# A change to a kernel

A Trainium2 kernel in raw Bass for eight cores. Each change is traced through the code before it is run; then its result is given, and at the end why.

## The inputs

From the reference program:

~~~python
D_MODEL = 1024
BATCH = 1
SEQ = 2048
DEPTH = 1
HEAD_DIM = 64
W_A = D_MODEL // 4
W_B = D_MODEL // 2
W_C = D_MODEL // 4
NH_A = W_A // HEAD_DIM
NH_B = W_B // HEAD_DIM
NG_C = 4
G_C = W_C // NG_C
N_HEADS_TOTAL = NH_A + NH_B + W_C // HEAD_DIM
MIX_WIDTH = W_A + W_B + W_C
IN_COLS = 2 * W_A + 3 * W_B + W_C
CHUNK = 128
SB_BLOCK = 128
POOL_WINDOWS = (2, 4, 8, 16)
D_FF = ((8 * D_MODEL // 3) + 127) // 128 * 128
CONV_WIDTH = 3
EPS = 1e-6
kernel_name = "hybrid_sgu_stickbreak_pool_convffn"
_drawn_inputs = setup_inputs
def setup_inputs(seed: int = 0) -> dict:
    key = jax.random.key(seed)
    ks = jax.random.split(key, 16)
    f32 = jnp.float32
    def nrm(k, shape, scale):
        return jax.random.normal(k, shape, f32) * scale
    return {
        "x": nrm(ks[0], (BATCH, SEQ, D_MODEL), 1.0),
        "norm1_g": 1.0 + nrm(ks[1], (DEPTH, D_MODEL), 0.05),
        "w_in": nrm(ks[2], (DEPTH, D_MODEL, IN_COLS), D_MODEL ** -0.5),
        "sgu_norm_g": 1.0 + nrm(ks[3], (DEPTH, W_A), 0.05),
        "sgu_w": nrm(ks[4], (DEPTH, NH_A, CHUNK, CHUNK), 0.05),
        "sgu_b": 1.0 + nrm(ks[5], (DEPTH, NH_A, CHUNK), 0.05),
        "pool_w": nrm(ks[6], (DEPTH, NG_C, G_C, G_C), G_C ** -0.5),
        "pool_scale": 1.0 + nrm(ks[7], (DEPTH, W_C), 0.05),
        "mix_norm_g": 1.0 + nrm(ks[8], (DEPTH, MIX_WIDTH), 0.05),
        "w_o": nrm(ks[9], (DEPTH, MIX_WIDTH, D_MODEL), MIX_WIDTH ** -0.5),
        "norm2_g": 1.0 + nrm(ks[10], (DEPTH, D_MODEL), 0.05),
        "w_up": nrm(ks[11], (DEPTH, D_MODEL, 2 * D_FF), D_MODEL ** -0.5),
        "conv_w": nrm(ks[12], (DEPTH, CONV_WIDTH, 2 * D_FF), CONV_WIDTH ** -0.5),
        "conv_b": nrm(ks[13], (DEPTH, 2 * D_FF), 0.01),
        "w_down": nrm(ks[14], (DEPTH, D_FF, D_MODEL), D_FF ** -0.5),
        "final_g": 1.0 + nrm(ks[15], (D_MODEL,), 0.05),
    }
def setup_inputs(seed=0):
    import zlib
    import numpy as np
    out = dict(_drawn_inputs(seed))
    spreads = {}
    factors = {'sgu_norm_g': 8.0, 'sgu_b': 7.794, 'pool_scale': 3.039, 'conv_b': 8.0}
    for name, (base, spread) in spreads.items():
        noise = np.random.default_rng([zlib.crc32(name.encode()), seed]).standard_normal(out[name].shape)
        drawn = base * np.exp(spread * noise) if base else spread * noise
        out[name] = __import__('jax').numpy.asarray(drawn.astype(out[name].dtype))
    for name, factor in factors.items():
        out[name] = (out[name] * factor).astype(out[name].dtype)
    return out
~~~

## The kernel

This version passes the check below. Parts that the changes do not touch are left out, as marked.

~~~python
from contextlib import ExitStack
import concourse.bass as bass
from concourse import mybir
F32 = mybir.dt.float32
F32R = mybir.dt.float32r
BF16 = mybir.dt.bfloat16
ACT = mybir.ActivationFunctionType
ALU = mybir.AluOpType
AX_X = mybir.AxisListType.X
P = 128
NCORES = 8
S, D = 2048, 1024
KD = D // P
HD, NHB = 64, 8
HALO = 2
BW = HALO + P
NBLK = 2
OWN = NBLK * P
TOK = NBLK * BW
NHALO = NBLK * HALO
TW = 256
NT = S // TW
BPT = TW // P
PADW = 16
DFF = 2816
NF = DFF // P
EPS = 1e-6
QSCALE = HD ** -0.5
POOL_WINDOWS = (2, 4, 8, 16)
FRONT = HALO + PADW
PW = FRONT + P
FIRSTW = NBLK * PW
HALO_ROWS = NHB * NHALO
HALF = NT // 2
# ... lines 35 to 42 left out
RING = 3
NJOBS = 4 * NT
X_OWN, X_PREV = NT + 1, NT
SQ_TILES = (X_OWN, X_PREV, NT - 1)
EXTRAS = [("p", 0), ("p", 1), ("u", 0), ("u", 1), ("v", 0), ("v", 1)]
NUP = 4
W_Q, W_UP, W_CTX, W_K, W_V, W_END = 0, 8, 16, 20, 28, 36
WRING = 6
# ... lines 51 to 58 left out
GROUPS = [range(2 * g, 2 * g + 2) for g in range(KD // 2)]
SQRING = 4
XQ = 4
KQ = KD // XQ
def step_in_tile(n):
    for T in range(NT):
# ... lines 65 to 68 left out
    T, part = NT - 1 - J // 4, J % 4
    return (T, 2 * (J // 4) + part) if part < 2 else None
def v_job(J):
    T, part = NT - 1 - J // 4, J % 4
    return (T, part - 2, 2 * (J // 4) + part - 2) if part >= 2 else None
def half_jobs(n):
    T, s = step_in_tile(n)
    if not T:
        return []
    some = [[0, 1], [2, 3], [4, 5], [6], [7]][s] if T >= HALF else [s] if s < 8 else []
    return [(4 * (NT - T) + a // 2, a % 2) for a in some]
def job_before(n):
    for J, half in half_jobs(n - 1):
# ... lines 82 to 91 left out
    return next(n for n, (tile, heads) in enumerate(UNITS) if tile == T and (h in heads or heads == h))
def x_step(n):
    T, s = step_in_tile(n)
    return (T - 2, s) if T is not None and T >= 2 else (None, None)
def square_step(X, b):
    return (2 if X + 2 >= HALF else 3) if b else 0
def mean_step(X):
    return 2 if X + 2 >= HALF else 4
def weighed_in_bank(n):
    return UNITS[n][0] >= HALF
def last_step(n):
    return n - FIRST[0] if n >= FIRST[0] else None
def two(ap):
    return ap.rearrange("p (b t) -> p b t", b=NBLK)
# ... lines 106 to 117 left out
        mm = pe.matmul(out, sl, mh, start=False, stop=last and i == n - 1)
# ... lines 119 to 129 left out
def lay(nc, start, items):
    out = {}
    for name, shape, dt in items:
        out[name] = place(nc, name, start, shape, dt)
        start += words(shape, dt)
    return out, start
def starts(start, items):
    out = []
    for _, shape, dt in items:
# ... lines 139 to 141 left out
def memory(nc):
# ... lines 143 to 165 left out
    at = dict(zip((n for n, _, _ in attention), starts(a0, attention)))
# ... lines 167 to 171 left out
    t, _ = lay(nc, b0, prefix)
    m.update(t)
    pre = dict(zip((n for n, _, _ in prefix), starts(b0, prefix)))
    t, _ = lay(nc, at["k_t0"], [("wq_hi", [P, KD, NHB * HD], F32R), ("wq_lo", [P, KD, NHB * HD], F32R)])
    m.update(t)
    t, _ = lay(nc, at["k_t0"], [("wc_hi", [P, KD, 256], F32R), ("wc_lo", [P, KD, 256], F32R)])
    m.update(t)
    t, _ = lay(nc, pre["wv_hi"], [("wup_hi", [P, KD, 512], F32R), ("wup_lo", [P, KD, 512], F32R)])
    m.update(t)
# ... lines 181 to 193 stand in the diff
    m.update(t)
    y_sb0 = pers["y_sb"]
    t, last = lay(nc, y_sb0, [("up_raw_more", [P, 2, KD * P], F32)])
    m.update(t)
# ... lines 198 to 201 left out
    t, last = lay(nc, y_sb0, [("sum2", [P, 2, FIRSTW], F32), ("sum4", [P, FIRSTW], F32), ("window", [P, 2, TOK], F32), ("inv_count", [P, 2, TOK], F32)])
    m.update(t)
    assert last <= y_sb0 + words([P, NHB * TOK])
    t, _ = lay(nc, pers["y_stat"], [("tok_mean", [P, 2 * NT], F32)])
    m.update(t)
    t, last = lay(nc, pre["x_hi0"], [("v_pad", [P, 4, 4, P], F32)])
    m.update(t)
    t, _ = lay(nc, pers["rstd_own"], [("pool_w", [P, 2, P], F32)])
# ... lines 210 to 214 left out
    t, _ = lay(nc, starts(b0, up)[1] + 2 * words([P, KD * P]), [(f"wo_{a}{i}", [P, KD, P], F32R) for i in (5, 4) for a in ("hi", "lo")])
# ... lines 216 to 219 left out
    t, last = lay(nc, max(sgu0, pre["x_raw"]), [("sgu_w", [P, 4, P], F32), ("sgu_b", [P, 2, TOK], F32), ("s_b", [P, TOK], F32)])
    m.update(t)
    assert last <= pre["x_tok"]
    t, _ = lay(nc, late1, [("x2_sq", [P, SQRING, TOK], F32), ("x2_sum", [P, TOK], F32), ("rstd2", [P, TOK], F32),
                           ("x2_spread", [P, BPT, P], F32), ("x2_spread_halo", [HALO, NBLK, P], F32)])
    m.update(t)
    t, last = lay(nc, b0, [("y_t", [P, KD, TOK], F32), ("y_sq", [P, 2, 2, TOK], F32)])
    m.update(t)
    assert last <= starts(b0, up)[1]
    t, _ = lay(nc, gate0 - words([P, BPT * 8 * HD]) - words([HALO, NBLK * 8 * HD]), [("head_spread", [P, BPT, 8, HD], F32), ("head_spread_halo", [HALO, NBLK, 8, HD], F32)])
# ... lines 230 to 232 left out
    t, last = lay(nc, x1, [("wd_raw", [P, 2, NF * P], F32), ("wd_hi0", [P, NF, P], F32R), ("wd_lo0", [P, NF, P], F32R)])
    m.update(t)
    assert last <= b0
    t, last = lay(nc, pers["u"], [("z_c", [P, 4, OWN], F32)])
    m.update(t)
    assert last <= y_sb0
    t, _ = lay(nc, b0, [("wd_hi1", [P, NF, P], F32R), ("wd_lo1", [P, NF, P], F32R), ("y_out", [P, KD, OWN], F32)])
    m.update(t)
    return m
def build(nc, io):
    m = memory(nc)
    with ExitStack() as ctx:
        def sem(name):
            return ctx.enter_context(nc.semaphore(name))
# ... lines 247 to 251 left out
        y_acc, misc = bank("y_acc"), bank("misc")
        z_banks = z + turned
        wide_bc = [y_acc] + proj
        g_loaded, gains_loaded, at_loaded, w_loaded = sem("g_loaded"), sem("gains_loaded"), sem("at_loaded"), sems("w_loaded", WRING)
        xr_loaded = sems("xr_loaded", 2)
        table_ready, const_zero, const_ready, comb_ready, carry_ready, index_ready = (
# ... lines 258 to 264 stand in the diff
            sem(n) for n in ("q_done", "q32_done", "q_high", "q_split", "q_halo_zero", "q_halo_ready"))
        q_moved = sem("q_moved")
        job_done, k32_done, k_high, k_split, v_high, v_split = (sem(n) for n in ("job_done", "k32_done", "k_high", "k_split", "v_high", "v_split"))
        k_moved = sem("k_moved")
        scores_done, keep_done, gate_done, carry_in, scan_done, carried, weighted, here_ready = (
            sem(n) for n in ("scores_done", "keep_done", "gate_done", "carry_in", "scan_done", "carried", "weighted", "here_ready"))
        turned_done, att_high, att_split, av_done, y_added, y_folded = (
            sem(n) for n in ("turned_done", "att_high", "att_split", "av_done", "y_added", "y_folded"))
        count_loaded, sgug_loaded, mix_loaded, pw_loaded, vp_loaded, res_loaded = (
            sem("count_loaded"), sem("sgug_loaded"), sem("mix_loaded"), sem("pw_loaded"), sem("vp_loaded"), sem("res_loaded"))
        extra_done, pads_zero, taken = (sem(n) for n in ("extra_done", "pads_zero", "taken"))
        v_gelu, v_squared, v_summed, v_mean, v_pow, v_normed, v_scaled, u_gelu = (
            sem(n) for n in ("v_gelu", "v_squared", "v_summed", "v_mean", "v_pow", "v_normed", "v_scaled", "u_gelu"))
# ... lines 278 to 294 left out
        ones = m["ones"]
# ... lines 296 to 300 left out
        def x_low(X):
            return m["xo_lo"] if X == X_OWN else m[f"x_lo{x_slot(X)}"]
        def x_width(X):
            return FIRSTW if X == X_OWN else TW
# ... lines 305 to 311 stand in the diff
            return two((m["xo_hi"] if part == 0 else m["xo_lo"])[:, k, :])[:, :, PADW:PW]
        def v_tokens(c, k):
            if c < NBLK:
                cols = slice(c * PW + FRONT, (c + 1) * PW)
                return m["xo_hi"][:, k, cols], m["xo_lo"][:, k, cols]
            cols = slice((c - NBLK) * P, (c - NBLK + 1) * P)
# ... lines 318 to 382 left out
        def halo_att(r):
            heads = UNITS[r][1]
            some = m["att_halo"][:].rearrange("p a c (h b t) -> p (a c) h b t", h=NHB, b=NBLK)
# ... lines 386 to 388 left out
        def _(sp):
            def load_x(X, q):
                i = quarter(X, q)
                if i >= 2:
                    sp.wait_ge(xhi_done, i - 1)
                    sp.wait_ge(xlo_done, i - 1)
                    sp.wait_ge(xsq_done, min(i - 1, len(SQ_TILES) * XQ))
                src = io["x_first"][q] if X == X_OWN else io["x_prev"][q] if X == X_PREV else io["x_tiles"][X, q]
                sp.dma_start(m["x_raw"][:, q % 2, 0:KQ * x_width(X)], src).then_inc(xr_loaded[q % 2], 16)
            def load_tokens(X, b):
# ... lines 399 to 406 stand in the diff
                    sp.wait_ge(w_split, w - WRING + 1)
                sp.dma_start(m["w_raw"][:, w % WRING], io["w_first"][w]).then_inc(w_loaded[w % WRING], 16)
            def move_k(J):
                T, e = k_job(J)
                sp.wait_ge(k_split, e + 1)
                if T + 2 < NT:
                    sp.wait_ge(scores_done, LAST[T + 2] + 1)
                if T == NT - 1:
                    sp.wait_ge(q_done, 1)
                for odd in range(2):
                    for a in range(2):
                        dst = k_t[T % 2][a * HD:(a + 1) * HD, 4 * (J % 4):4 * (J % 4) + 4, :]
                        dst = dst.rearrange("p (j o) t -> p j o t", o=2)[:, :, odd].bitcast(F32)
                        src = m["k_tmp"][odd * HD:(odd + 1) * HD, a].rearrange("p (j t) -> p j t", j=2)
                        sp.dma_start(dst, src).then_inc(k_moved, 16)
            sp.dma_start(m["g1"][:], io["g1"]).then_inc(g_loaded, 16)
            for q in range(XQ):
                load_x(X_OWN, q)
                load_w(2 * q)
# ... lines 426 to 467 stand in the diff
            load_x(NT - 3, 1)
            load_tokens(NT - 3, 0)
            for n in range(FIRST[0] + 3):
                J = job_before(n)
                if J is not None and k_job(J):
                    move_k(J)
# ... lines 474 to 538 left out
        def _(pool):
# ... lines 540 to 559 left out
            def inverse_rms(X):
                pool.wait_ge(mean_done, X_OWN - X + 1)
                if X == X_OWN:
                    pool.tensor_tensor(m["front_stat"][:, 1], m["front_stat"][:, 0], m["minus_half"][0:FRONT, 0:NBLK], ALU.pow)
                pool.tensor_tensor(m["rcol"][:, rcols(X)], m["meansq"][:, rcols(X)], m["minus_half"][:, 0:2], ALU.pow).then_inc(pow_done, 1)
            def low_k(J):
                _, e = k_job(J)
                pool.wait_ge(k_high, e + 1)
                low = m["k_tmp"][:, 1]
                pool.tensor_tensor(low.bitcast(F32R), low, m["k_tmp"][:, 0], ALU.subtract).then_inc(k_split, 1)
            def bring_carry(n):
# ... lines 571 to 577 stand in the diff
                    pool.wait_ge(weighted, n - RING + 1)
                pool.tensor_copy(carry_col(n), carry_of(n)).then_inc(carry_in, 1)
            def weigh(n):
                r, w = rows(n), parts(n)
                pool.wait_ge(scan_done, n + 1)
                pool.tensor_copy(carry_of(n), m["keep"][0:r, n % RING, 0:w, 0]).then_inc(carried, 1)
# ... lines 584 to 588 left out
                pool.tensor_tensor(g, m["keep"][0:r, n % RING, 0:w, 1:TW + 1], g, ALU.mult).then_inc(weighted, 1)
# ... lines 590 to 604 left out
            def add_windows():
                for n, (out, a, b) in enumerate(window_steps):
                    if n:
                        pool.wait_ge(window_step, n)
                    else:
                        pool.wait_ge(taken, 2)
                    pool.tensor_tensor(out, a, b, ALU.add).then_inc(window_step, 1)
                pool.wait_ge(window_step, len(window_steps))
            def subtract_token():
                pool.wait_ge(count_loaded, 16)
                pool.tensor_tensor(window[:], window[:], m["inv_count"][:], ALU.mult).then_inc(window_mean, 1)
                pool.wait_ge(window_mean, 1)
                for j in range(2):
                    pool.tensor_tensor(own_cols(tok[:, j], 0), two(window[:, j]), own_cols(tok[:, j], 0), ALU.subtract).then_inc(pooled_done, 1)
# ... lines 619 to 621 left out
            def inverse_heads(g):
                cols, w = group_cols(g), 2 * len(GROUPS[g])
# ... lines 624 to 630 left out
            inverse_rms(X_OWN)
            for q in range(XQ):
                low_x(X_PREV, q)
# ... lines 634 to 652 stand in the diff
                    low_k(J)
                if n < NU:
# ... lines 655 to 658 left out
                if s is not None and s < XQ:
# ... lines 660 to 665 stand in the diff
                if n == FIRST[1]:
# ... lines 667 to 679 left out
            def sum_squares(dc, squared, summed, cols):
                pool.wait_ge(squared, dc + 1)
                sq, total = m["x2_sq"][:, dc % SQRING, cols], m["x2_sum"][:, cols]
# ... lines 683 to 707 left out
        def _(act):
            def high_w(w):
                act.wait_ge(w_loaded[w % WRING], 16 * (w // WRING + 1))
                if w == W_CTX:
# ... lines 712 to 718 stand in the diff
                        k = 2 * (w - W_CTX) + a
                        high = act.activation(w_home(w, 0)[:, a], raw[:, a], ACT.Copy, scale=m["g1"][:, k:k + 1])
                    high.then_inc(w_high, 1)
                else:
                    k = w % KD if w < W_CTX else (w - W_K) % KD
                    act.activation(w_home(w, 0), m["w_raw"][:, w % WRING], ACT.Copy, scale=m["g1"][:, k:k + 1]).then_inc(w_high, 1)
            def high_x(X, q):
                i = quarter(X, q)
                act.wait_ge(xr_loaded[q % 2], 16 * (i // 2 + 1))
                if X == NT - 2:
                    act.wait_ge(extra_done, len(EXTRAS))
                if X + 2 < NT:
                    act.wait_ge(job_done, 4 * (NT - 2 - X))
                act.activation(x_high(X)[:, q * KQ:(q + 1) * KQ, 0:x_width(X)], x_raw(X, q), ACT.Copy).then_inc(xhi_done, 1)
# ... lines 733 to 740 stand in the diff
                act.wait_ge(tok_loaded, 16 * (i + 1))
                act.activation(m["x_tok"][:], m["x_tok"][:], ACT.Square, scale=D ** -0.5,
                               accum_out=m["tok_mean"][:, 2 * X + b:2 * X + b + 1]).then_inc(tok_squared, 1)
            def keep_own():
                act.wait_ge(bc_done, 1)
                act.activation(m["rstd_own"][:], misc[:, 512 - FIRSTW:512], ACT.Copy).then_inc(own_done, 1)
            def keep_rms(X):
                act.wait_ge(bc_done, X_OWN - X)
                if X < NT - 2:
                    act.wait_ge(k32_done, 2 * (NT - 2 - X))
                act.activation(m["rstd_bc"][:, X % 2], misc[:, 256:512], ACT.Copy).then_inc(rbc_done, 1)
            def high_k(J):
                _, e = k_job(J)
                act.wait_ge(k32_done, e + 1)
                act.activation(m["k_tmp"][:, 0].bitcast(F32R), m["k_tmp"][:, 1], ACT.Copy).then_inc(k_high, 1)
            def high_v(J):
# ... lines 757 to 764 stand in the diff
                    act.wait_ge(av_done, sums_before(FIRST[T + 1]))
                act.activation(v_t[T % 2][:, b, :, 0, :], job_bank(J)[:].rearrange("p (h e) -> p h e", h=NHB), ACT.Copy,
                               scale=m["rcol"][:, 2 * T + b:2 * T + b + 1]).then_inc(v_high, 1)
            def gates(n):
                r, w = rows(n), parts(n)
# ... lines 770 to 776 stand in the diff
                zz = z[n % 2][0:r, 0:w * TW].rearrange("p (b t) -> p b t", b=w)
                act.activation(m["keep"][0:r, n % RING, 0:w, 0:TW], zz, ACT.Sigmoid, scale=-1.0).then_inc(keep_done, 1)
# ... lines 779 to 784 left out
            def high_att(r):
                T, heads = UNITS[r]
                act.wait_ge(turned_done, r + 1)
                if heads:
# ... lines 789 to 791 left out
                    act.activation(halo, halo_att(r), ACT.Copy)
                    act.activation(att_columns(r, 0, slice(HALO, BW)), turned[r % 2][:].rearrange("p (c t) -> p c t", t=P), ACT.Copy).then_inc(att_high, 1)
                else:
# ... lines 795 to 803 stand in the diff
            for q in range(XQ):
                high_x(X_OWN, q)
# ... lines 806 to 853 stand in the diff
            def scale_c():
                act.wait_ge(gains_loaded, 80)
                for j in range(2):
                    act.wait_ge(pool_done, j + 1)
                    act.activation(m["y_t"][:, 6 + j], proj[j][:, 0:TOK], ACT.Copy, scale=m["pool_scale"][:, j:j + 1]).then_inc(yc_done, 1)
# ... lines 859 to 863 left out
            def high_o(dc):
# ... lines 865 to 869 left out
                act.activation(wo_hi[dc % WORING][:], m["wo_raw"][:, dc % 2].rearrange("p (k d) -> p k d", k=KD), ACT.Copy).then_inc(wo_high, 1)
            def high_y(at):
                c = ORDER[at]
                act.wait_ge(y_normed, at + 1)
                act.activation(m["y_hi"][:, c], m["y_t"][:, c], ACT.Copy, scale=m["g_mix"][:, c:c + 1]).then_inc(y_high, 1)
            for n in range(NU + AV_LAG):
# ... lines 876 to 883 stand in the diff
                        high_k(J)
# ... lines 885 to 891 left out
                if s is not None and s < XQ:
                    high_x(X, s)
                for b in range(BPT):
# ... lines 895 to 901 stand in the diff
                    act.wait_ge(yc_done, 2)
# ... lines 903 to 991 left out
        def _(dve):
            def low_w(w):
                dve.wait_ge(w_high, w + 1)
                if W_CTX <= w < W_K:
                    raw = m["w_raw"][:, w % WRING].rearrange("p (a n) -> p a n", a=2)
                    for a in range(2):
                        k = 2 * (w - W_CTX) + a
                        low = dve.scalar_tensor_tensor(out=w_home(w, 1)[:, a], in0=raw[:, a], scalar=m["g1"][:, k:k + 1], in1=w_home(w, 0)[:, a].bitcast(F32),
                                                       op0=ALU.mult, op1=ALU.subtract)
                    low.then_inc(w_split, 1)
                else:
# ... lines 1003 to 1014 stand in the diff
                    dve.wait_ge(table_ready, 1)
                    dve.tensor_scalar(m["front_stat"][:, 0], misc[0:FRONT, 4:8:2], 1.0 / D, EPS, ALU.mult, ALU.add)
                dve.tensor_scalar(m["meansq"][:, rcols(X)], misc[:, 0:4:2], 1.0 / D, EPS, ALU.mult, ALU.add).then_inc(mean_done, 1)
            def mean_tokens(X):
                dve.wait_ge(tok_squared, token_block(X, 1) + 1)
                dve.tensor_scalar(m["meansq"][:, rcols(X)], m["tok_mean"][:, rcols(X)], 1.0, EPS, ALU.mult, ALU.add).then_inc(mean_done, 1)
            def spread_rms(X):
                dve.wait_ge(pow_done, X_OWN - X + 1)
                if X < X_OWN:
                    dve.wait_ge(bc_done, max(X_OWN - 1 - X, 1))
                if X == X_OWN:
                    dve.tensor_copy(m["spread"][0:FRONT, BPT:BPT + NBLK], m["front_stat"][:, 1].unsqueeze(2).to_broadcast([FRONT, NBLK, P]))
                dve.tensor_copy(m["spread"][:, 0:BPT], m["rcol"][:, rcols(X)].unsqueeze(2).to_broadcast([P, BPT, P])).then_inc(spread_done, 1)
            def scale_k(J):
                T, e = k_job(J)
                dve.wait_ge(job_done, J + 1)
                dve.wait_ge(rbc_done, NT - T)
                if e:
                    dve.wait_ge(k_moved, 64 * e)
                dve.tensor_tensor(m["k_tmp"][:, 1].rearrange("p (j t) -> p j t", j=2), proj[J % 2][:].rearrange("p (j t) -> p j t", j=2),
                                  m["rstd_bc"][:, T % 2].unsqueeze(1).to_broadcast([P, 2, TW]), ALU.mult).then_inc(k32_done, 1)
# ... lines 1036 to 1102 left out
            def take(kind, j):
                out = extra_bank[kind, j]
                dve.wait_ge(extra_done, EXTRAS.index((kind, j)) + 1)
                if kind == "u":
                    dve.tensor_tensor(two(m["u"][:, j]), two(out[:, 0:TOK]), two(m["rstd_own"][:])[:, :, PADW:PW], ALU.mult).then_inc(taken, 1)
                elif kind == "p":
# ... lines 1109 to 1175 stand in the diff
                dve.tensor_copy(dst, src.bitcast(F32)).then_inc(q_halo_ready, 1)
# ... lines 1177 to 1184 stand in the diff
                dve.tensor_reduce(m["v_stat"][:, 0], m["v_sq"][:].rearrange("p b (h e) -> p (b h) e", h=4), AX_X, ALU.add).then_inc(v_summed, 1)
                dve.wait_ge(v_summed, 1)
                dve.tensor_scalar(m["v_stat"][:, 1], m["v_stat"][:, 0], 1.0 / HD, EPS, ALU.mult, ALU.add).then_inc(v_mean, 1)
            def norm_v():
                dve.wait_ge(v_pow, 1)
                dve.tensor_tensor(vh, vh, m["v_stat"][:, 2].unsqueeze(2).to_broadcast([P, 16, HD]), ALU.mult).then_inc(v_normed, 1)
# ... lines 1191 to 1194 left out
            def head_means(g):
                cols = group_cols(g)
# ... lines 1197 to 1200 left out
            def spread_heads(g):
                cols, w = group_cols(g), 2 * len(GROUPS[g])
# ... lines 1203 to 1226 left out
            def low_o(dc):
                dve.wait_ge(wo_high, dc + 1)
                dve.tensor_tensor(wo_lo[dc % WORING][:], m["wo_raw"][:, dc % 2].rearrange("p (k d) -> p k d", k=KD),
                                  wo_hi[dc % WORING][:].bitcast(F32), ALU.subtract).then_inc(wo_split, 1)
            for n in range(NU + AV_LAG):
                if n == AV_LAG:
# ... lines 1233 to 1240 stand in the diff
                if n < NU:
                    scan(n)
# ... lines 1243 to 1246 left out
                J = job_before(n)
# ... lines 1248 to 1257 left out
                    square_means_v()
                if n == 2:
# ... lines 1260 to 1267 stand in the diff
                    gate_a(1)
                if step in (7, 8):
# ... lines 1270 to 1389 left out
        def _(pe):
# ... lines 1391 to 1397 left out
            def project(J, half):
# ... lines 1399 to 1407 left out
                else:
                    b, kh = J % 4 - 2, KD // 2
                    ts = slice(b * P, (b + 1) * P)
                    mm = split_products(pe, proj[J % 2][:], [(xh[:, k, ts], xl[:, k, ts], m["wv_hi"][:, k], m["wv_lo"][:, k])
                                                             for k in range(half * kh, (half + 1) * kh)], first=half == 0, last=half == 1)
                if half == 1:
# ... lines 1414 to 1429 stand in the diff
                own = two(misc[:, 512 - FIRSTW:512])
                for b in range(NBLK):
                    pe.transpose(own[:, b, 0:FRONT], m["spread"][0:FRONT, BPT + b], ident[0:FRONT, 0:FRONT])
                    mm = pe.transpose(own[:, b, FRONT:PW], m["spread"][:, b], ident[:])
                mm.then_inc(bc_done, 1)
            def turn_rms(X):
                pe.wait_ge(spread_done, X_OWN - X)
                pe.wait_ge(own_done, 1)
                if X < NT - 1:
                    pe.wait_ge(rbc_done, NT - 1 - X)
                for b in range(BPT):
                    mm = pe.transpose(misc[:, 256 + b * P:256 + (b + 1) * P], m["spread"][:, b], ident[:])
                mm.then_inc(bc_done, 1)
            def scores(n):
# ... lines 1444 to 1450 stand in the diff
                    else:
                        pe.wait_ge(gate_done, n - 1)
# ... lines 1453 to 1499 left out
            for k in range(KD):
                pe.wait_ge(xlo_done, k // KQ + 1)
                pe.wait_ge(w_split, k + 1)
                for j in range(4):
                    cs = slice(j * P, (j + 1) * P)
# ... lines 1505 to 1510 stand in the diff
                out = extra_bank[kind, j]
                if kind == "p":
# ... lines 1513 to 1526 stand in the diff
                mm = project_up("u", 1, k)
            mm.then_inc(extra_done, 1)
# ... lines 1529 to 1540 left out
            sum_x(X_PREV)
            project_context(1)
            xh, xl = x_high(NT - 1), x_low(NT - 1)
# ... lines 1544 to 1550 stand in the diff
                        pe.wait_ge(taken, j // 2 + 1)
                    cs = slice(j * P, (j + 1) * P)
                    mm = split_products(pe, job_bank(j // 2)[:, j % 2 * TW:(j % 2 + 1) * TW],
                                        [(m["wk_hi"][:, k, cs], m["wk_lo"][:, k, cs], xh[:, k], xl[:, k])],
# ... lines 1555 to 1564 stand in the diff
                            pe.wait_ge(taken, 3)
                        else:
# ... lines 1567 to 1644 left out
            for n in range(NU + AV_LAG):
# ... lines 1646 to 1652 left out
                sums = sums_of(n - AV_LAG) if n >= AV_LAG else []
                if sums:
# ... lines 1655 to 1664 stand in the diff
                    project(*halves[0])
                if len(sums) > 1:
# ... lines 1667 to 1772 left out
        half = slice(g % 2 * HD, g % 2 * HD + HD)
# ... lines 1774 to 1803 left out
        before = np.maximum(np.concatenate([np.arange(b - HALO, b + P) for b in begin]).astype(np.float32) + 1, 1)
        at = np.full((P, 2, NT), -1.0, np.float32)
        for T in range(NT):
# ... lines 1807 to 1820 left out
    io = {n: nc.dram_tensor(f"in_{n}", v.shape, F32, kind="ExternalInput").ap() for n, v in {**shared, **own[0]}.items()}
# ... lines 1822 to 1828 left out
~~~

## The check

Each version is built for the chip and then run in the instruction-level simulator with its race detector on. The run must end, and the outputs must be finite and agree with the reference within bounds. A version can fail by a data race, a semaphore race, a deadlock, NaN or inf, wrong values, a read of memory that it has not written, or a refusal by the build. The simulator fills memory that was never written with NaN and refuses most reads of bytes that still belong to an earlier tile. The race detector takes semaphore waits and drains, with what follows from them, as order. Queue order serves between TensorE's matmuls and transposes, except in the row-tile case below; on another engine it does not order a compute instruction's write after an earlier compute instruction's read, whatever the distance. It also counts as data races, when nothing orders them, two engines on one PSUM bank and 32-partition quadrant, reads included; two matmuls from different row tiles of one tiling mode into one bank and quadrant; and two Pool instructions in which different Q7 cores both read or both write the same 16 partitions, the cores being counted from each operand's start partition. A wait on an engine's compute instruction covers its earlier compute instructions. Most reads of SBUF or PSUM bytes last written under another tensor's name are refused, padding included.

## Change 1, to the kernel above

~~~diff
--- before.py
+++ after.py
@@ -181,13 +181,13 @@
     t, last = lay(nc, pre["wk_hi"], [("xo_hi", [P, KD, FIRSTW], F32R), ("xo_lo", [P, KD, FIRSTW], F32R), ("xo_sq", [P, KD, FIRSTW], F32)])
     m.update(t)
     assert last <= pre["wv_hi"]
-    t, _ = lay(nc, at["v_t1"], [("x_sq", [P, KD, TW], F32)])
+    t, _ = lay(nc, at["v_t1"], [("xp_sq", [P, KD, TW], F32)])
+    m.update(t)
+    t, _ = lay(nc, at["k_t1"], [("xk_sq", [P, KD, TW], F32)])
     m.update(t)
     t, _ = lay(nc, at["v_t0"], [("v_sq", [P, 4, 256], F32)])
     m.update(t)
-    t, _ = lay(nc, pre["x_tok"], [("x_sum", [P, FIRSTW], F32)])
-    m.update(t)
-    t, last = lay(nc, at["keep"], [("w_raw", [P, WRING, NHB * HD], F32), ("q_tmp", [P, 4, 2, TOK], F32)])
+    t, last = lay(nc, at["keep"], [("w_raw", [P, WRING, NHB * HD], F32), ("q_tmp", [P, 4, TOK], F32)])
     m.update(t)
     assert last <= b0
     t, _ = lay(nc, at["k_t1"], [("y_hi", [P, KD, TOK], F32R), ("y_lo", [P, KD, TOK], F32R)])
@@ -258,7 +258,7 @@
             sem(n) for n in ("table_ready", "const_zero", "const_ready", "comb_ready", "carry_ready", "index_ready"))
         tok_loaded, tok_squared = sem("tok_loaded"), sem("tok_squared")
         w_high, w_split = sem("w_high"), sem("w_split")
-        xhi_done, xlo_done, xsq_done, x_summed = (sem(n) for n in ("xhi_done", "xlo_done", "xsq_done", "x_summed"))
+        xhi_done, xlo_done, xsq_done = (sem(n) for n in ("xhi_done", "xlo_done", "xsq_done"))
         stat_done, mean_done, pow_done, spread_done, bc_done, rbc_done, own_done = (
             sem(n) for n in ("stat_done", "mean_done", "pow_done", "spread_done", "bc_done", "rbc_done", "own_done"))
         q_done, q32_done, q_high, q_split, q_halo_zero, q_halo_ready = (
@@ -305,7 +305,7 @@
         def x_raw(X, q):
             return m["x_raw"][:, q % 2, 0:KQ * x_width(X)].rearrange("p (k t) -> p k t", k=KQ)
         def x_squares(X):
-            return m["xo_sq"] if X == X_OWN else m["x_sq"]
+            return m["xo_sq"] if X == X_OWN else m["xp_sq"] if X == X_PREV else m["xk_sq"]
         def quarter(X, q):
             return XQ * (X_OWN - X) + q
         def x_own(part, k):
@@ -399,8 +399,6 @@
                 i = token_block(X, b)
                 if i:
                     sp.wait_ge(tok_squared, i)
-                else:
-                    sp.wait_ge(stat_done, len(SQ_TILES))
                 sp.dma_start(m["x_tok"][:], io["x_tokens"][X, b]).then_inc(tok_loaded, 16)
             def load_w(w):
                 if w >= WRING:
@@ -426,42 +424,35 @@
                 load_w(2 * q + 1)
             for w in range(W_UP, W_CTX):
                 load_w(w)
-            load_x(X_PREV, 0)
-            load_x(X_PREV, 1)
-            load_w(W_CTX)
-            load_w(W_CTX + 1)
-            load_x(X_PREV, 2)
-            load_x(X_PREV, 3)
-            load_w(W_CTX + 2)
-            load_w(W_CTX + 3)
+            for half in range(2):
+                load_x(X_PREV, 2 * half)
+                load_x(X_PREV, 2 * half + 1)
+                load_w(W_CTX + 2 * half)
+                load_w(W_CTX + 2 * half + 1)
             sp.dma_start(m["inv_count"][:], io["inv_count"]).then_inc(count_loaded, 16)
             load_x(NT - 1, 0)
             load_x(NT - 1, 1)
-            load_w(W_K)
-            load_w(W_K + 1)
+            sp.wait_ge(q_split, 2)
+            for odd in range(2):
+                rs, other = slice(odd * HD, (odd + 1) * HD), slice((1 - odd) * HD, (2 - odd) * HD)
+                src, dst = (m["q_t"][some].rearrange("p (j o) a t -> p o j (a t)", o=2)[:, odd].bitcast(F32) for some in (rs, other))
+                sp.dma_start(dst, src).then_inc(q_moved, 16)
+            for w in range(W_K, W_K + 4):
+                load_w(w)
             load_x(NT - 1, 2)
             load_x(NT - 1, 3)
-            for w in range(W_K + 2, W_V):
+            for w in range(W_K + 4, W_END):
                 load_w(w)
             sp.dma_start(m["query_at"][:], io["query_at"]).then_inc(at_loaded, 16)
-            sp.dma_start(m["sgu_g"][:], io["sgu_g"].to_broadcast([P, 256])).then_inc(sgug_loaded, 16)
-            sp.wait_ge(q_split, 1)
-            for odd in range(2):
-                for half in range(2):
-                    dst = m["q_t"][half * HD:(half + 1) * HD].rearrange("p (j o) a t -> p o j (a t)", o=2)[:, odd].bitcast(F32)
-                    sp.dma_start(dst, m["q_tmp"][odd * HD:(odd + 1) * HD].rearrange("p j a t -> p j (a t)")).then_inc(q_moved, 16)
-            for w in range(W_V, W_V + 4):
-                load_w(w)
             load_x(NT - 2, 0)
             load_x(NT - 2, 1)
-            for w in range(W_V + 4, W_END):
-                load_w(w)
             move_k(0)
-            move_k(1)
             load_x(NT - 2, 2)
             load_x(NT - 2, 3)
+            move_k(1)
             load_tokens(NT - 2, 0)
             load_tokens(NT - 2, 1)
+            sp.dma_start(m["sgu_g"][:], io["sgu_g"].to_broadcast([P, 256])).then_inc(sgug_loaded, 16)
             for n, src in (("g2", "g2"), ("g_mix", "g_mix"), ("g_final", "g_final"), ("conv", "conv"), ("pool_scale", "pool_scale")):
                 sp.dma_start(m[n][:], io[src]).then_inc(gains_loaded, 16)
             load_x(NT - 3, 0)
@@ -571,7 +562,7 @@
                 if n == 0:
                     pool.wait_ge(carry_ready, 1)
                     pool.wait_ge(w_split, W_END)
-                    pool.wait_ge(q_moved, 64)
+                    pool.wait_ge(q_moved, 32)
                 if carry_from(n):
                     pool.wait_ge(carried, carry_from(n))
                 if n >= RING:
@@ -634,19 +625,18 @@
             for q in range(XQ):
                 low_x(NT - 1, q)
                 if q == 1:
+                    add_windows()
+                    subtract_token()
                     inverse_rms(X_PREV)
-            add_windows()
-            subtract_token()
             inverse_rms(NT - 1)
-            low_k(0)
             low_x(NT - 2, 0)
             low_x(NT - 2, 1)
-            low_k(1)
+            low_k(0)
             low_x(NT - 2, 2)
             low_x(NT - 2, 3)
+            low_k(1)
             bring_carry(0)
             bring_carry(1)
-            inverse_rms(NT - 2)
             for n in range(NU + AV_LAG):
                 J = job_before(n)
                 if J is not None and k_job(J):
@@ -660,6 +650,8 @@
                     low_x(X, s)
                 if X is not None and s == mean_step(X):
                     inverse_rms(X)
+                if n == 0:
+                    inverse_rms(NT - 2)
                 if n == 1:
                     pool.wait_ge(v_mean, 1)
                     pool.tensor_tensor(m["v_stat"][:, 2], m["v_stat"][:, 1], m["minus_half"][:, 0:16], ALU.pow).then_inc(v_pow, 1)
@@ -712,7 +704,6 @@
                     act.wait_ge(q_done, 1)
                 if w == W_K:
                     act.wait_ge(extra_done, NUP + 1)
-                    act.wait_ge(x_summed, 1)
                 if W_CTX <= w < W_K:
                     raw = m["w_raw"][:, w % WRING].rearrange("p (a n) -> p a n", a=2)
                     for a in range(2):
@@ -733,8 +724,6 @@
             def square_x(X, q):
                 if X == X_PREV:
                     act.wait_ge(q_done, 1)
-                if X == NT - 1:
-                    act.wait_ge(x_summed, 2)
                 act.activation(x_squares(X)[:, q * KQ:(q + 1) * KQ], x_raw(X, q), ACT.Square).then_inc(xsq_done, 1)
             def square_tokens(X, b):
                 i = token_block(X, b)
@@ -757,8 +746,6 @@
                 T, b, e = v_job(J)
                 act.wait_ge(job_done, J + 1)
                 act.wait_ge(pow_done, X_OWN - T + 1)
-                if T == NT - 1:
-                    act.wait_ge(x_summed, len(SQ_TILES))
                 if T == NT - 2:
                     act.wait_ge(v_summed, 1)
                 if T + 2 < NT:
@@ -770,7 +757,7 @@
                 act.wait_ge(scores_done, n + 1)
                 if n == 0:
                     act.wait_ge(w_split, W_END)
-                    act.wait_ge(q_moved, 64)
+                    act.wait_ge(q_moved, 32)
                 if n >= RING:
                     act.wait_ge(weighted, n - RING + 1)
                     act.wait_ge(carried, n - RING + 1)
@@ -795,9 +782,10 @@
                     if r:
                         act.wait_ge(att_high, r)
                     act.activation(m["att_halo"][:, 0], turned[r % 2][:, 0:BPT * HALO_ROWS].rearrange("p (c q) -> p c q", c=BPT), ACT.Copy).then_inc(att_high, 1)
-            def high_q():
+            def high_q(odd):
                 act.wait_ge(q32_done, 4)
-                act.activation(m["q_tmp"][:, :, 0].bitcast(F32R), m["q_tmp"][:, :, 1], ACT.Copy).then_inc(q_high, 1)
+                rs = slice(odd * HD, (odd + 1) * HD)
+                act.activation(m["q_t"][rs].rearrange("p (j o) a t -> p o j a t", o=2)[:, odd, :, 0], m["q_tmp"][rs], ACT.Copy).then_inc(q_high, 1)
             act.wait_ge(const_ready, 1)
             act.activation(m["front_stat"][:, 0], ones[0:FRONT, 0:NBLK], ACT.Copy).then_inc(table_ready, 1)
             act.wait_ge(g_loaded, 16)
@@ -806,48 +794,49 @@
                 high_w(2 * q)
                 high_w(2 * q + 1)
                 square_x(X_OWN, q)
-            for w in range(W_UP, W_UP + 6):
+            for w in range(W_UP, W_CTX):
                 high_w(w)
+            for q in range(2):
+                high_x(X_PREV, q)
+                square_x(X_PREV, q)
             keep_own()
-            for w in range(W_UP + 6, W_CTX):
+            high_w(W_CTX)
+            high_w(W_CTX + 1)
+            high_q(0)
+            high_q(1)
+            for q in range(2, XQ):
+                high_x(X_PREV, q)
+                square_x(X_PREV, q)
+            high_w(W_CTX + 2)
+            high_w(W_CTX + 3)
+            for q in range(2):
+                high_x(NT - 1, q)
+                square_x(NT - 1, q)
+            for w in range(W_K, W_K + 4):
                 high_w(w)
-            high_q()
-            for half in range(2):
-                for q in range(2 * half, 2 * half + 2):
-                    high_x(X_PREV, q)
-                    square_x(X_PREV, q)
-                for w in range(2 * half, 2 * half + 2):
-                    high_w(W_CTX + w)
-            for half in range(2):
-                for q in range(2 * half, 2 * half + 2):
-                    high_x(NT - 1, q)
-                    square_x(NT - 1, q)
-                for w in range(2 * half, 2 * half + 2):
-                    high_w(W_K + w)
-            for w in range(W_K + 4, W_V):
+            for q in range(2, XQ):
+                high_x(NT - 1, q)
+                square_x(NT - 1, q)
+            for w in range(W_K + 4, W_V + 2):
                 high_w(w)
             keep_rms(NT - 1)
-            for w in range(W_V, W_V + 4):
+            for w in range(W_V + 2, W_V + 6):
                 high_w(w)
-            high_k(0)
             high_x(NT - 2, 0)
             high_x(NT - 2, 1)
-            high_w(W_V + 4)
-            high_w(W_V + 5)
-            high_k(1)
+            high_k(0)
             high_w(W_V + 6)
             high_w(W_V + 7)
             high_x(NT - 2, 2)
             high_x(NT - 2, 3)
+            high_k(1)
             act.wait_ge(taken, len(EXTRAS) + 2)
             act.activation(m["u"][:], m["u"][:], ACT.Gelu).then_inc(u_gelu, 1)
             act.activation(m["v"][:], m["v"][:], ACT.Gelu).then_inc(v_gelu, 1)
-            square_tokens(NT - 2, 0)
+            act.wait_ge(v_gelu, 1)
+            act.activation(m["v_sq"][:], m["v"][:], ACT.Square).then_inc(v_squared, 1)
             high_v(2)
             high_v(3)
-            square_tokens(NT - 2, 1)
-            act.wait_ge(v_gelu, 1)
-            act.activation(m["v_sq"][:], m["v"][:], ACT.Square).then_inc(v_squared, 1)
             def copy_b(j):
                 act.wait_ge(yb_done, j + 1)
                 act.activation(m["y_t"][:, 2 + j], proj[j % 2][:, 0:TOK], ACT.Copy).then_inc(yb_copied, 1)
@@ -876,8 +865,8 @@
                 if n < NU:
                     gates(n)
                 X, s = x_step(n)
-                if X is not None and s == mean_step(X) + 2:
-                    keep_rms(X)
+                if n == 1:
+                    keep_rms(NT - 2)
                 J = job_before(n)
                 if J is not None:
                     if k_job(J):
@@ -895,7 +884,10 @@
                     if X is not None and s == square_step(X, b):
                         square_tokens(X, b)
                 if n == 0:
-                    keep_rms(NT - 2)
+                    square_tokens(NT - 2, 0)
+                    square_tokens(NT - 2, 1)
+                if X is not None and s == mean_step(X) + 2:
+                    keep_rms(X)
                 if step == 5:
                     scale_c()
                 if step == 6:
@@ -1003,12 +995,6 @@
                     k = w % KD if w < W_CTX else (w - W_K) % KD
                     dve.scalar_tensor_tensor(out=w_home(w, 1), in0=m["w_raw"][:, w % WRING], scalar=m["g1"][:, k:k + 1], in1=w_home(w, 0).bitcast(F32),
                                              op0=ALU.mult, op1=ALU.subtract).then_inc(w_split, 1)
-            def sum_squares_x(X):
-                i = SQ_TILES.index(X)
-                dve.wait_ge(xsq_done, XQ * (i + 1))
-                if i:
-                    dve.wait_ge(stat_done, i)
-                dve.tensor_reduce(m["x_sum"][:, 0:x_width(X)], x_squares(X)[:].rearrange("p k t -> p t k"), AX_X, ALU.add).then_inc(x_summed, 1)
             def mean_rms(X):
                 dve.wait_ge(stat_done, SQ_TILES.index(X) + 1)
                 if X == X_OWN:
@@ -1109,67 +1095,62 @@
                     dve.tensor_tensor(m["p_t"][:, j], out[:, 0:FIRSTW], m["rstd_own"][:], ALU.mult).then_inc(taken, 1)
                 else:
                     X = X_OWN if j == 0 else X_PREV
+                    dve.wait_ge(pow_done, j + 1)
                     for b in range(2):
                         dve.tensor_scalar(m["v"][:, 2 * j + b], out[:, b * 256:(b + 1) * 256], m["rcol"][:, 2 * X + b:2 * X + b + 1], None, ALU.mult).then_inc(taken, 1)
             def scale_q(j):
                 dve.wait_ge(own_done, 1)
                 dve.wait_ge(q_done, 1)
-                dve.scalar_tensor_tensor(out=two(m["q_tmp"][:, j, 1]), in0=two(z_banks[j][:, 0:TOK]), scalar=QSCALE, in1=two(m["rstd_own"][:])[:, :, PADW:PW],
+                dve.scalar_tensor_tensor(out=two(m["q_tmp"][:, j]), in0=two(z_banks[j][:, 0:TOK]), scalar=QSCALE, in1=two(m["rstd_own"][:])[:, :, PADW:PW],
                                          op0=ALU.mult, op1=ALU.mult).then_inc(q32_done, 1)
-            def low_q():
-                dve.wait_ge(q_high, 1)
-                low = m["q_tmp"][:, :, 1]
-                dve.tensor_tensor(low.bitcast(F32R), low, m["q_tmp"][:, :, 0], ALU.subtract).then_inc(q_split, 1)
-            for w in range(W_Q, W_UP):
+            def low_q(odd):
+                dve.wait_ge(q_high, odd + 1)
+                rs = slice(odd * HD, (odd + 1) * HD)
+                q = m["q_t"][rs].rearrange("p (j o) a t -> p o j a t", o=2)[:, odd]
+                dve.tensor_tensor(q[:, :, 1], m["q_tmp"][rs], q[:, :, 0].bitcast(F32), ALU.subtract).then_inc(q_split, 1)
+            for w in range(W_Q, W_UP + 6):
                 low_w(w)
-            sum_squares_x(X_OWN)
-            low_w(W_UP)
-            low_w(W_UP + 1)
             mean_rms(X_OWN)
-            low_w(W_UP + 2)
+            low_w(W_UP + 6)
+            low_w(W_UP + 7)
             spread_rms(X_OWN)
-            for w in range(W_UP + 3, W_UP + 6):
-                low_w(w)
             for j in range(4):
                 scale_q(j)
-            low_w(W_UP + 6)
-            low_w(W_UP + 7)
-            low_q()
-            for w in range(W_CTX, W_K):
-                low_w(w)
-            sum_squares_x(X_PREV)
+            low_w(W_CTX)
+            low_w(W_CTX + 1)
+            low_q(0)
+            low_q(1)
             take("p", 0)
             take("p", 1)
             take("u", 0)
+            low_w(W_CTX + 2)
+            low_w(W_CTX + 3)
             take("u", 1)
-            mean_rms(X_PREV)
-            sum_squares_x(NT - 1)
-            for w in range(W_K, W_K + 4):
-                low_w(w)
-            take("v", 0)
-            mean_rms(NT - 1)
-            low_w(W_K + 4)
-            low_w(W_K + 5)
-            spread_rms(NT - 1)
-            low_w(W_K + 6)
-            low_w(W_K + 7)
-            take("v", 1)
             dve.wait_ge(const_ready, 5)
             dve.wait_ge(const_zero, 3)
             for half in range(2):
                 rs = slice(half * HD, (half + 1) * HD)
                 for e in range(2):
                     dve.tensor_copy(m["comb"][rs, e, e * HD:(e + 1) * HD], ident[rs, rs]).then_inc(comb_ready, 1)
-            for w in range(W_V, W_V + 4):
+            take("v", 0)
+            mean_rms(X_PREV)
+            for w in range(W_K, W_K + 4):
+                low_w(w)
+            take("v", 1)
+            for w in range(W_K + 4, W_K + 6):
+                low_w(w)
+            mean_rms(NT - 1)
+            low_w(W_K + 6)
+            low_w(W_K + 7)
+            spread_rms(NT - 1)
+            for w in range(W_V, W_V + 6):
                 low_w(w)
             scale_k(0)
-            low_w(W_V + 4)
-            low_w(W_V + 5)
-            scale_k(1)
             low_w(W_V + 6)
             low_w(W_V + 7)
+            scale_k(1)
             dve.wait_ge(q_halo_zero, 1)
-            dve.wait_ge(q_moved, 64)
+            dve.wait_ge(q_moved, 32)
             for a in range(2):
                 dst = m["q_halo"][:].rearrange("p (h x) -> p h x", h=NHB)[:, :, a * HALO_ROWS:a * HALO_ROWS + NHALO].rearrange("p h (b t) -> p h b t", b=NBLK)
                 src = m["q_t"][:, :, a].rearrange("p h (b t) -> p h b t", b=NBLK)[:, :, :, 0:HALO]
@@ -1177,8 +1158,6 @@
             mark_queries(NT - 1)
             low_v(2)
             low_v(3)
-            mean_tokens(NT - 2)
-            spread_rms(NT - 2)
             vh = m["v"][:].rearrange("p b (h e) -> p (b h) e", h=4)
             def square_means_v():
                 dve.wait_ge(v_squared, 1)
@@ -1233,8 +1212,8 @@
                     dve.wait_ge(pooled_done, 2)
                 T, s = step_in_tile(n)
                 X, _ = x_step(n)
-                if X is not None and s == mean_step(X) + 1:
-                    spread_rms(X)
+                if n == 1:
+                    spread_rms(NT - 2)
                 sums = sums_of(n - AV_LAG) if n >= AV_LAG else []
                 if sums:
                     add_y(sums[0])
@@ -1260,8 +1239,12 @@
                     norm_v()
                 if n == 3:
                     gain_v()
+                if n == 0:
+                    mean_tokens(NT - 2)
                 if X is not None and s == mean_step(X):
                     mean_tokens(X)
+                if X is not None and s == mean_step(X) + 1:
+                    spread_rms(X)
                 step = last_step(n)
                 if step == 6:
                     gate_a(0)
@@ -1414,16 +1397,18 @@
                     mm.then_inc(job_done, 1)
             def sum_x(X):
                 i = SQ_TILES.index(X)
-                pe.wait_ge(x_summed, i + 1)
                 if i:
                     pe.wait_ge(mean_done, i)
                     pe.wait_ge(own_done, 1)
-                cols = [slice(b * PW + FRONT, (b + 1) * PW) if X == X_OWN else slice(b * P, (b + 1) * P) for b in range(BPT)]
+                pe.wait_ge(xsq_done, XQ * (i + 1))
+                sq = x_squares(X)
+                groups = [(slice(2 * b, 2 * b + 2), P, b * P) for b in range(BPT)]
                 if X == X_OWN:
-                    for b in range(NBLK):
-                        pe.matmul(misc[0:FRONT, 4 + 2 * b:6 + 2 * b], m["x_sum"][:, b * PW:b * PW + FRONT], ones[:], start=True, stop=True)
-                for b in range(BPT):
-                    mm = pe.matmul(misc[:, 2 * b:2 * b + 2], m["x_sum"][:, cols[b]], ones[:], start=True, stop=True)
+                    groups = [(slice(2 * b, 2 * b + 2), P, b * PW + FRONT) for b in range(NBLK)]
+                    groups += [(slice(4 + 2 * b, 6 + 2 * b), FRONT, b * PW) for b in range(NBLK)]
+                for cols, w, t0 in groups:
+                    for k in range(KD):
+                        mm = pe.matmul(misc[0:w, cols], sq[:, k, t0:t0 + w], ones[:], start=k == 0, stop=k == KD - 1)
                 mm.then_inc(stat_done, 1)
             def turn_own():
                 pe.wait_ge(spread_done, 1)
@@ -1444,7 +1429,7 @@
                 T, heads = UNITS[n]
                 pe.wait_ge(k_moved, 64 * (2 * (NT - 1 - T) + 2))
                 if n == 0:
-                    pe.wait_ge(q_moved, 64)
+                    pe.wait_ge(q_moved, 32)
                 if n >= 2:
                     if weighed_in_bank(n - 2):
                         pe.wait_ge(weighted, n - 1)
@@ -1505,6 +1490,7 @@
                     mm = split_products(pe, two(z_banks[j][:, 0:TOK]), [(m["wq_hi"][:, k, cs], m["wq_lo"][:, k, cs], x_own(0, k), x_own(1, k))],
                                         first=k == 0, last=k == KD - 1)
             mm.then_inc(q_done, 1)
+            sum_x(X_OWN)
             def project_up(kind, j, k):
                 col = (2 * (kind == "p") + j) * P
                 w = (m["wup_hi"][:, k, col:col + P], m["wup_lo"][:, k, col:col + P])
@@ -1513,14 +1499,12 @@
                     return split_products(pe, out[:, 0:FIRSTW], [(*w, m["xo_hi"][:, k], m["xo_lo"][:, k])], first=k == 0, last=k == KD - 1)
                 return split_products(pe, two(out[:, 0:TOK]), [(*w, x_own(0, k), x_own(1, k))], first=k == 0, last=k == KD - 1)
             for k in range(KD):
-                if k == 1:
-                    sum_x(X_OWN)
                 pe.wait_ge(w_split, W_UP + k + 1)
                 for kind, j in EXTRAS[:3]:
                     mm = project_up(kind, j, k)
                     if k == KD - 1:
                         mm.then_inc(extra_done, 1)
-                if k == 3:
+                if k == 5:
                     turn_own()
             pe.wait_ge(q32_done, 1)
             for k in range(KD):
@@ -1544,7 +1528,7 @@
             for k in range(KD):
                 pe.wait_ge(w_split, W_K + k + 1)
                 pe.wait_ge(xlo_done, 2 * XQ + k // KQ + 1)
-                if k == 3:
+                if k == 4:
                     sum_x(NT - 1)
                 for j in range(4):
                     if k == 0 and j % 2 == 0:
@@ -1555,10 +1539,10 @@
                                         first=k == j % 2 == 0, last=k == KD - 1 and j % 2 == 1)
                     if k == KD - 1 and j % 2:
                         mm.then_inc(job_done, 1)
-                if k == 6:
-                    turn_rms(NT - 1)
             for k in range(KD):
                 pe.wait_ge(w_split, W_V + k + 1)
+                if k == 1:
+                    turn_rms(NT - 1)
                 for b in range(BPT):
                     if k == 0:
                         if b == 0:
@@ -1655,10 +1639,10 @@
                     multiply_v(sums[0])
                 if TURN_LAG <= n < NU + TURN_LAG:
                     turn(n - TURN_LAG)
-                if n == 0:
+                if n == 1:
                     turn_rms(NT - 2)
                 X, s = x_step(n)
-                if X is not None and s == mean_step(X) + 1:
+                if X is not None and s == mean_step(X) + 2:
                     turn_rms(X)
                 halves = half_jobs(n)
                 if halves:
~~~

### Trace

**Step 1. The diff, hunk by hunk.**
- memory: `x_sq` becomes `xp_sq` at v_t1 and `xk_sq` at k_t1. `x_sum` goes, and `q_tmp` halves to `[P, 4, TOK]`.
- Semaphore `x_summed` goes. `x_squares` picks among three buffers.
- `load_tokens`: the `stat_done` wait for block 0 goes.
- SP prefix: loads are reordered, and q moves by two DMAs (`q_moved` 32) inside `q_t`. `sgu_g` goes after the tokens.
- Pool: `add_windows`, `low_k` and `inverse_rms(NT - 2)` move, the last into trip n == 0.
- ACT: `high_q(odd)` writes `q_t`. The prefix is reordered. `square_tokens(NT - 2, b)` leaves the prefix for n == 0, and `keep_rms(NT - 2)` goes to n == 1.
- DVE: `sum_squares_x` goes, `low_q(odd)` writes `q_t`, and takes and means are reordered. `mean_tokens(NT - 2)` moves to n == 0 and `spread_rms(NT - 2)` to n == 1.
- PE: `sum_x` sums over k by matmul. `turn_own`, `turn_rms` and the sums move.

**Step 2. Are the new square buffers free?** `xp_sq` and `xk_sq` hold 8 x 256 = 2048 words each. `wq_hi` and `wq_lo` run 8192 words from k_t0. `square_x(X_PREV, q)` waits `q_done` 1, and the squares of NT-1 follow it on ACT, so the wq reads are over. `wc_lo` lies 2048 words above k_t0. Whether that is k_t1 depends on the attention list, which is left out. `y_hi` and `y_lo` at k_t1 take 4160 words, which suggests k_t1 then v_t1, but this stays unproved. The later writers are clear: `high_v(2)` waits `job_done` 3, which follows `sum_x(X_PREV)` on PE. `move_k(0)` depends on `job_done` 1, which follows `sum_x(NT - 1)` at k == 4.

**Step 3. Accumulation in misc.** Each group runs k = 0..7 with `start=k == 0`, and groups run one after another. The Trainium skill's PSUM page says `first_mm` clears bits but not data, so a finished group keeps its sums. Reads by DVE are covered by `mean_done` i and by ACT's `own_done` 1 before the next `sum_x`. `ones` reaches PE through `const_ready` on ACT and then `xsq_done`. Shapes are 18 or 128 rows by 2 columns, which is legal. Removing `x_summed` before `W_K` is covered: `xo_sq` is read by PE before `extra_done` 5.

**Step 4. The q path.** For odd = 0, `high_q` writes `q_t[0:64]` heads 0,2,4,6 plane 0 after `q32_done` 4. `low_q` waits `q_high` 1 and writes plane 1, with both inputs starting at partition 0. For odd = 1 everything starts at 64. SP waits `q_split` 2, then copies each half to the other, on disjoint heads. Two DMAs give 32, and every printed `q_moved` wait is 32. Where `q_t` lies is left out. The values match the old layout.

**Step 5. Does the prefix run through?** DVE splits up to `W_UP + 5`, giving `w_split` 14, which is what PE's k == 5 needs before `turn_own`. `mean_rms(X_OWN)` needs `stat_done` 1, issued after `q_done`. ACT reaches `keep_own` after two X_PREV quarters, whose loads need only counts 3 and 4. `load_w(20)` needs `w_split` 15 after `q_split` 2, and DVE has 18. `sum_x(NT - 1)` needs `mean_done` 2 and `xsq_done` 12. ACT's quarters 2 and 3 need loads i = 10 and 11, whose counts are met. `keep_rms(NT - 1)` needs `bc_done` 2. PE's turn at W_V k == 1 needs `w_split` 30, and ACT has raised 30 highs by `range(W_K + 4, W_V + 2)`. `move_k(0)` follows loads i = 12 and 13, so `high_k(0)` can come. The K moves then complete.

**Step 6. Tokens on SP against ACT.** SP now issues, in order: `load_tokens(NT - 2, 0)`, `load_tokens(NT - 2, 1)`, `sgu_g`, five gains, `load_x(NT - 3, 0)`, `load_x(NT - 3, 1)`, `load_tokens(NT - 3, 0)`. The second has i = 1 and runs `sp.wait_ge(tok_squared, i)`, that is tok_squared >= 1. Which ACT instruction gives the first increment? The prefix calls are deleted, so `square_tokens` now appears only inside the n loop.

**Step 7. ACT trip n = 0.** The first unit belongs to T = 7 with s = 0, since jobs of T start at `4 * (NT - T)` and the last steps count from `FIRST[0]`. `x_step(0)` gives X = 5, s = 0. ACT's printed order is `gates(0)`, then `if s is not None and s < XQ: high_x(X, s)`, then the `square_step` loop, then `if n == 0: square_tokens(NT - 2, 0)`.
- `high_x(5, 0)`: i = 4 * (9 - 5) + 0 = 16. It waits `xr_loaded[0]` >= 16 * 9 = 144. Even quarters up to i = 14 give 8 x 16 = 128. The ninth is `load_x(NT - 3, 0)`, queued on SP behind `load_tokens(NT - 2, 1)`.
- SP is held at tok_squared >= 1, whose increment is on ACT behind `high_x(5, 0)`.

Could an earlier increment break the ring? The `square_step` loop is also after `high_x`, and `square_step(5, 0)` is 0, so at s = 0 it calls `square_tokens(5, 0)` before the NT-2 ones. With i = 2 that waits `tok_loaded` >= 48. Only 16 is present, and the third load itself waits tok_squared >= 2. This is a second ring, independent of the first. No other queue prints an increment of `tok_squared`.

**Step 8. Was it safe before?** The old ACT prefix squared both NT-2 blocks ahead of the loop, so SP passed on to `load_x(NT - 3, 0)` before ACT asked for it. The move is what closes the ring. Lines 885 to 891 are left out, but the printed `high_x` and `square_step` calls already precede the new block.

**Step 9. Remaining moves.** Pool's `inverse_rms(NT - 2)` at n == 0 waits `mean_done` 4 from DVE's `mean_tokens(NT - 2)`, which waits `tok_squared` 2, so both stall behind the same ring. PE's `turn_rms(NT - 2)` at n == 1 stalls too.

**Step 10. Weighing.** The sums, q path and prefix counts close, apart from two unseen placements. The ring between SP's `tok_squared` wait and ACT's `high_x(5, 0)` follows from printed waits on in-order queues and holds on every schedule. The forecast is that the run stops in trip 0 with SP and ACT waiting on each other.

Verdict before the run: it deadlocks (chance of passing: 3 in 100).

### Result

The version deadlocked.

~~~text
DeadlockException: Deadlock detected!
simulate(): machine quiescent with 18 timeline(s) still parked — deadlock:
  core 0 I-1473: parked on SemWait { wait: SyncWait { sync_type: semaphore, id: 109, ant_name: Some("xr_loaded0"), wait_mode: sem_ge_imm, wait_value: Some(144), wait_reg: None }, receive_overhead_ns: 4 }
  core 0 I-196: parked on SemWait { wait: SyncWait { sync_type: semaphore, id: 118, ant_name: Some("tok_squared"), wait_mode: sem_ge_imm, wait_value: Some(1), wait_reg: None }, receive_overhead_ns: 0 }
  core 0 I-2917: parked on SemWait { wait: SyncWait { sync_type: semaphore, id: 118, ant_name: Some("tok_squared"), wait_mode: sem_ge_imm, wait_value: Some(2), wait_reg: None }, receive_overhead_ns: 7 }
  core 0 I-4935: parked on SemWait { wait: SyncWait { sync_type: semaphore, id: 127, ant_name: Some("spread_done"), wait_mode: sem_ge_imm, wait_value: Some(3), wait_reg: None }, receive_overhead_ns: 12 }
  core 0 I-691: parked on SemWait { wait: SyncWait { sync_type: semaphore, id: 121, ant_name: Some("xhi_done"), wait_mode: sem_ge_imm, wait_value: Some(17), wait_reg: None }, receive_overhead_ns: 35 }
[cut]
~~~

## Trying a fix

Step 7 found it. `xr_loaded0` at 144 is ACT's `high_x(5, 0)`; `tok_squared` at 1 is SP's second token load, and at 2 DVE's mean. Both NT - 2 squares must precede `high_x` and `square_tokens(5, 0)`, which closes Step 7's second ring too.

~~~diff
--- before.py
+++ after.py
@@ -866,4 +866,7 @@
                     gates(n)
                 X, s = x_step(n)
+                if n == 0:
+                    square_tokens(NT - 2, 0)
+                    square_tokens(NT - 2, 1)
                 if n == 1:
                     keep_rms(NT - 2)
@@ -884,7 +887,4 @@
                     if X is not None and s == square_step(X, b):
                         square_tokens(X, b)
-                if n == 0:
-                    square_tokens(NT - 2, 0)
-                    square_tokens(NT - 2, 1)
                 if X is not None and s == mean_step(X) + 2:
                     keep_rms(X)
~~~

Both K moves precede the token loads on SP, so `gates(0)` can pass. The two squares then raise `tok_squared` to 2, releasing SP for `load_x(NT - 3, 0)` and the third token load before ACT asks for them. No count or space changes. The risk is a fault hidden behind trip 0: a race over the new square buffers, whose placement is unseen, or a ring around `keep_rms(NT - 2)` at n == 1, since its neighbours are partly left out. Chance of passing: 82 in 100.

The patched version passed the check.

The pass confirms that with both NT - 2 squares ahead of `high_x` in trip 0 the run ends, without a race in the simulator; the patched version was not run on a chip. The patch cures the fault. The try asks for more than the waits do: `load_x(NT - 3, 0)` stands behind only the wait for `tok_squared` 1, so the first NT - 2 square alone must precede `high_x(5, 0)`. The second must precede `square_tokens(5, 0)`, whose load waits for `tok_squared` 2. The squares stay out of the prefix, as the change meant. What is given up is that `high_x(5, 0)` now stands behind both squares on ACT. The try's ring around `keep_rms(NT - 2)` did not appear.

## Why change 1 failed

The deciding rule is that an in-order queue must not hold the release of a buffer behind a wait for a load that another queue issues only after that buffer's reload. It comes from the code's waits and from in-order issue. Before the change, ACT squared both NT - 2 blocks ahead of the loop, which protected these lines. A chip would hang too; the Trainium skill's page on debugging hangs names unsatisfiable semaphore waits as a cause. Not run there.

The trace in hindsight. The forecast was right. Step 7 decided it, with step 6's SP order. The recounts of i = 16, 144 against 128, and `tok_loaded` 48 against 16 hold.

The failing run never reached step 7's second ring; the patched version puts the NT - 2 squares before `square_tokens(5, 0)` as well, and its pass agrees with that reading. Step 7 took unit 0 as tile 7 although `UNITS` is left out; the parked 144 bears this out. The reason that step 7 gives for it is wrong: by `v_job` and `half_jobs`, the jobs from `4 * (NT - T)` on are those of tile T - 1, issued during the units of T, and neither they nor the last steps show which tile unit 0 has. The placements doubted in steps 2 and 4 (`k_t1`, `v_t1`, `q_t`) are not settled by the deadlock itself; the patched version keeps them and passed, which speaks for them in the simulator.

To carry over. When a consumer that frees a buffer moves later on its queue, as from a prefix into a loop, check what stands before it on its own queue, and whether any of that waits for a load queued behind the buffer's next reload.
